# A change to a kernel

A Trainium2 kernel in Tile. Each change is traced through the code before it is run; then its result is given, and at the end why.

## The inputs

From the reference program:

~~~python
D_MODEL = 1024
BATCH = 1
SEQ = 256
DEPTH = 2
MOBA_HEADS = 8
HEAD_DIM = 64
MOBA_BLOCK = 256
MOBA_TOPK = 3
MOBA_Q_CHUNK = 16
MLA_HEADS = 8
MLA_Q_LORA = 384
MLA_KV_LORA = 256
MLA_NOPE = 64
MLA_ROPE = 32
MLA_V = 64
ROPE_THETA = 10000.0
DIFF_HEADS = 4
DIFF_QK = 64
DIFF_V = 2 * DIFF_QK
PLE_DIM = 256
Q_BLOCK = 128
NORM_EPS = 1e-5
NEG = -1e30
MOBA_W = MOBA_HEADS * HEAD_DIM
MLA_W = MLA_HEADS * MLA_V
DIFF_W = DIFF_HEADS * DIFF_V
DIFF_QK_W = DIFF_HEADS * 2 * DIFF_QK
IN_SIZES = (MOBA_W, MOBA_W, MOBA_W, MOBA_W,
            MLA_Q_LORA, MLA_KV_LORA, MLA_ROPE, MLA_W,
            DIFF_QK_W, DIFF_QK_W, DIFF_W, DIFF_W)
IN_WIDTH = sum(IN_SIZES)
N_BRANCH = 3
ALPHA = (2 * DEPTH) ** 0.25
BETA = (8 * DEPTH) ** -0.25
CHUNK = 64
SB_BLOCK = 128
RET_HEADS = 4
RET_DIM = 128
SB_HEADS = 4
SB_DIM = 128
SSM_HEADS = 8
SSM_HEAD_DIM = 64
SSM_STATE = 128
SSM_GROUPS = 2
SSM_CONV = 4
D_FF = 2816
ROPE_BASE = 10000.0
NORM_EPS_2 = 1e-6
N_SUB = 3
RET_W = RET_HEADS * RET_DIM
def setup_inputs(seed=0):
    out = dict(first_inputs(seed))
    for name, value in second_inputs(seed + 1).items():
        if name != "x":
            out[name + "_2"] = value
    return out
def setup_inputs(seed=0):
    import zlib
    import numpy as np
    out = dict(_drawn_inputs(seed))
    spreads = {}
    factors = {'mla_q_norm_g': 8.0, 'mla_kv_norm_g': 8.0, 'diff_subln_g': 8.0, 'b_merge': 8.0}
    for name, (base, spread) in spreads.items():
        noise = np.random.default_rng([zlib.crc32(name.encode()), seed]).standard_normal(out[name].shape)
        drawn = base * np.exp(spread * noise) if base else spread * noise
        out[name] = __import__('jax').numpy.asarray(drawn.astype(out[name].dtype))
    for name, factor in factors.items():
        out[name] = (out[name] * factor).astype(out[name].dtype)
    return out
~~~

## The kernel

This version passes the check below. Parts that the changes do not touch are left out, as marked.

~~~python
import math
from itertools import chain
from contextlib import ExitStack, contextmanager, nullcontext
import numpy as np
import concourse.bass as bass
from concourse import mybir
F32 = mybir.dt.float32
F32R = mybir.dt.float32r
I32 = mybir.dt.int32
AF = mybir.ActivationFunctionType
ALU = mybir.AluOpType
PSUM = bass.MemoryType.PSUM
P = 128
S = 256
D = 1024
NK = D // P
DEPTH = 2
FF = 2816
NF = FF // P
SW = S + 4
ALPHA = (2 * DEPTH) ** 0.25
BIG = 3.0e38
RATE_FIRST = 0.4
RATE_FFN = 0.45
RATE_MIX = 0
RATE_HEADS = 0.1
# ... lines 27 to 32 stand in the diff
    VEC += [
        (f"gq{_l}", 3),
        (f"gkv{_l}", 2),
        (f"subg{_l}", 1),
        (f"bm{_l}", 24),
        (f"lng{_l}", 8),
        (f"lnb{_l}", 8),
        (f"lam{_l}", 256),
        (f"adab{_l}", 72),
        (f"nf1{_l}", 8),
        (f"nmx{_l}", 8),
        (f"nf2{_l}", 8),
        (f"cw{_l}", 32),
        (f"cvb{_l}", 8),
        (f"dsk{_l}", 4),
        (f"gn{_l}", 4),
        (f"ssn{_l}", 4),
# ... lines 50 to 53 left out
VOFF = {}
# ... lines 55 to 61 left out
def tables():
# ... lines 63 to 97 left out
    cc = np.concatenate([np.concatenate([c[16 * g : 16 * g + 16]] * 2) for g in range(4)])
    ss = np.concatenate([np.concatenate([-sn[16 * g : 16 * g + 16], sn[16 * g : 16 * g + 16]]) for g in range(4)])
    t2 = np.concatenate([cc, ss, lt, le] + rt, axis=1)
# ... lines 101 to 107 left out
class Host:
# ... lines 109 to 140 left out
    def unit(self, spec):
        form, key, k0, nk, n0, nn = spec
        m = self.mat(key)
        if form == "n":
            a = m[k0 * P : (k0 + nk) * P, n0 * P : (n0 + nn) * P].reshape(nk, P, nn, P)
            return a.transpose(1, 2, 0, 3).reshape(P, nn * nk * P)
        if form == "v":
            a = m[k0 * P : (k0 + nk) * P, n0 : n0 + nn].reshape(nk, P, nn)
            return a.transpose(1, 0, 2).reshape(P, nk * nn)
        return m[:, n0 * P : (n0 + 1) * P].T
# ... lines 151 to 182 left out
def mix(main, side, at=0.0):
# ... lines 184 to 188 left out
    done = 0
# ... lines 190 to 199 left out
def staged(n, *stages):
    for i in range(n + len(stages) - 1):
        for a, st in enumerate(stages):
            if 0 <= i - a < n:
                st(i - a)
def pipeline(n, *stages):
    seq = []
    for i in range(n + len(stages) - 1):
        for a, f in enumerate(stages):
# ... lines 209 to 212 left out
class Look:
    def __init__(self, gen):
        self.gen, self.q = gen, []
    def more(self, n=1):
        for _ in range(n):
            u = next(self.gen, None)
            if u is not None:
                self.q.append(u)
    def then(self, gen):
        self.gen = chain(self.gen, gen)
    def take(self):
        if not self.q:
            self.more()
        return self.q.pop(0)
    def __next__(self):
        return self.take()
class Builder:
    def __init__(self, tc, wflat, d, out, dry=False):
        self.tc, self.nc = tc, tc.nc
        self.V, self.A, self.T, self.G = tc.nc.vector, tc.nc.scalar, tc.nc.tensor, tc.nc.gpsimd
# ... lines 233 to 247 left out
        self.halves = {}
    def lut(self, grp, *a, **k):
        new = []
        if grp != self.lgrp:
            if grp == "ln":
                new.append(self.A.preload_act_table_set("natural_log_exp_and_others"))
            prev, self.lops, self.lgrp, head = self.lops, [], grp, True
        else:
            prev, head = self.lops[:1], False
        new.append(self.A.activation(*a, **k))
        for b in new:
            for p in prev:
                self.tc.add_manual_dep(
                    b.ins, p.ins.name,
                    mybir.DependencyInfo(mybir.DependencyClass.NoSync, mybir.DependencyReason.DATA),
                    reason="table",
                )
            if head:
                prev = [b]
                head = False
            self.lops.append(b)
# ... lines 269 to 299 left out
    def inorder(self):
        traced = self.nc.cur_bb.bb.instructions
        n = len(traced)
        last = self.chain
        yield
        for i in traced[n:]:
            if i.engine not in ORDERED:
                continue
            if i.engine in last:
                self.tc.add_manual_dep(
                    i, last[i.engine].name,
# ... lines 311 to 313 left out
            last[i.engine] = i
        self.dv = last.get(mybir.EngineType.DVE)
    def after(self, bi):
        return nullcontext() if bi is None else self.tc.issue_after(bi)
    def weights(self, specs):
        i = 0
        while i < len(specs):
            n = self.groups.pop(0) if self.groups else 2
            part = specs[i : i + n]
            i += n
            for spec, r in zip(part, self.fetch(part)):
                w = self.width(spec)
                h = self.wp.tile([P, 1024], F32R, name="wh")
                l = self.wp.tile([P, 1024], F32R, name="wl")
                self.A.activation(h[:, :w], r, AF.Copy)
                self.V.tensor_tensor(l[:, :w], r, h[:, :w].bitcast(F32), op=ALU.subtract)
                if not self.hold:
                    self.credit += self.ada_rate * w / 1024.0
                yield h, l
            if self.credit >= 2.0 and not self.hold:
                self.credit -= 2.0
# ... lines 335 to 347 stand in the diff
        specs = [("n", key, k0, nk, n0 + j, min(per, n0 + nn - n0 - j)) for j in range(0, nn, per)]
        j = 0
        for spec, (h, l) in zip(specs, self.weights(specs)):
            for a in range(spec[5]):
                ps = self.bank()[:, :S]
                for k in range(nk):
                    c = slice((a * nk + k) * P, (a * nk + k + 1) * P)
                    self.mm3(ps, h[:, c], l[:, c], X[k], k == 0, k == nk - 1)
                yield j, ps
                j += 1
    def steps(self, gen, fn):
        it = iter(gen)
        def step():
            j, ps = next(it)
            fn(j, ps)
        return step
    def vsteps(self, key, nk, n0, X, done):
        specs = [("v", key, k, 2, n0, 512) for k in range(0, nk, 2)]
        gen = self.weights(specs)
        st = {}
        def mk(i):
            def step():
                if i == 0:
                    st["ps"] = [self.bank(), self.bank()]
                h, l = next(gen)
                for kk in range(2):
                    k = 2 * i + kk
                    c = slice(kk * 512, kk * 512 + 512)
                    for m in range(2):
                        t = slice(m * P, m * P + P)
                        ps = st["ps"][m]
                        T = self.T
# ... lines 380 to 385 left out
        return [mk(i) for i in range(nk // 2)]
    def nsteps(self, key, k0, nk, n0, nn, X, fn, per=1):
        gen = self.ntiles(key, k0, nk, n0, nn, X, per)
        one = self.steps(gen, fn)
        return [one] * nn
    def vec(self, n, j=0, c=None):
        o, cc = VOFF[n]
        return self.vt[:, o + j : o + j + (cc - j if c is None else c)]
    def act(self, key=None):
        if key is None:
            return self.actw()[:, :S]
        if key in self.halves:
            return self.halves.pop(key)
        t = self.ap2.tile([P, 2 * SW], F32, name="pair")
        self.halves[key] = t[:, S : 2 * S]
        return t[:, :S]
    def actw(self):
# ... lines 403 to 409 stand in the diff
    def split(self, src, scale=None):
        p = self.pair()
        h, l = p[0], p[1]
        if scale is None:
            self.A.activation(h, src, AF.Copy)
            self.V.tensor_tensor(l, src, h.bitcast(F32), op=ALU.subtract)
        else:
            self.A.activation(h, src, AF.Copy, scale=scale)
            self.V.scalar_tensor_tensor(l, src, scale, h.bitcast(F32), op0=ALU.mult, op1=ALU.subtract)
        return p
    def small(self, c):
        return self.sp.tile([P, 8], F32, name="small")[:, :c]
    def rsqrt(self, v, c):
        V = self.V
        y = self.small(c)
        t = self.small(c)
        V.tensor_scalar(y.bitcast(I32), v.bitcast(I32), -0.5, 1597463007.0, op0=ALU.mult, op1=ALU.add)
# ... lines 427 to 432 left out
        V = self.V
# ... lines 434 to 455 left out
    def stat_add(self, cols, part, first, last):
        for m in range(2):
            self.T.matmul(
                cols[m][:, 0:1], part[:, m * P : m * P + P], self.ones[:, 0:1], start=first, stop=last
# ... lines 460 to 474 left out
    def gate2(self, ps, key):
        th = self.act()
        self.lut("exp", th, ps, AF.Tanh, scale=0.5)
        z = self.act(key)
        self.V.scalar_tensor_tensor(z, th, 1.0, ps, op0=ALU.add, op1=ALU.mult)
        return z
    def softmax(self, ps, tab):
        V, A = self.V, self.A
# ... lines 483 to 486 left out
        for i, c in enumerate((slice(0, P), slice(P, 384))):
            V.tensor_tensor_reduce(
                s[:, c], ps[:, c], tab[:, c], scale=1.0, scalar=BIG, op0=ALU.add, op1=ALU.min,
                accum_out=mn[:, i : i + 1],
            )
            self.lut("exp", s[:, c], s[:, c], AF.Exp, scale=-1.0, bias=mn[:, i : i + 1], accum_out=sm[:, i : i + 1])
# ... lines 493 to 495 left out
        ps = self.scb()
# ... lines 497 to 502 left out
    def turned(self, pr):
        T = self.T
# ... lines 505 to 509 left out
        self.A.activation(pt, tp[:, :384], AF.Copy)
        return pt
    def stpv(self, pt, v, c, o):
        T = self.T
        T.matmul(o, v[0][:, c], pt[:, 0:S], start=True, stop=False)
        T.matmul(o[:, P:S], v[1][:, c], pt[:, S:384], start=False, stop=True)
    def stpv2(self, pts, v, c0, o):
        T = self.T
# ... lines 518 to 527 left out
    def ple_mm(self, X, unit, a):
        ps = self.bank()[:, :S]
        for k in range(2):
            c = slice((a * 2 + k) * P, (a * 2 + k + 1) * P)
            self.mm3(ps, unit[0][:, c], unit[1][:, c], X[k], k == 0, k == 1)
        return ps
    def ple_out(self, ps):
        t = self.act("ple")
        self.A.activation(t, ps, AF.Copy, scale=0.5)
# ... lines 537 to 539 left out
    def start(self, done):
# ... lines 541 to 545 left out
        gen = Look(self.weights(specs))
        pw, X, xr, ps = [], [], [], {}
        with self.inorder():
            xp = self.ple_in(0)
            gen.more(3)
            for j in range(NK):
# ... lines 552 to 556 left out
                if j > 0:
                    pw.append(self.ple_out(ps.pop(j - 1)))
# ... lines 559 to 568 left out
            pw.append(self.ple_out(ps.pop(7)))
            prev = None
            for j in range(6):
                out = self.bank()[:, :S]
                for k0, nk in ((0, 2), (2, 2), (4, 4)) if j == 0 else ((0, NK),):
                    wh, wl = gen.take()
                    for k in range(nk):
                        c = slice(k * P, k * P + P)
                        x = X[k0 + k]
                        self.mm3(out, wh[:, c], wl[:, c], x, k0 + k == 0, k0 + k == NK - 1)
                    gen.more()
                if j == 3:
                    self.late.pop(0)()
                if j == 5:
                    self.load_tab("rope", TAB1, "t1")
                if prev is not None:
# ... lines 585 to 588 left out
    def layer1(self, li, begin):
        V, A, T, G = self.V, self.A, self.T, self.G
# ... lines 591 to 596 left out
        def evac(dst, key, scale=None):
            def done(j, ps):
                t = self.act(key)
                if scale is None:
                    A.activation(t, ps, AF.Copy)
                else:
                    A.activation(t, ps, AF.Copy, scale=scale)
# ... lines 604 to 608 left out
        def latdone(j, ps, own=False):
            if j < 5:
                c = ps
                if not own:
                    c = self.act()
                    A.activation(c, ps, AF.Copy)
# ... lines 615 to 625 left out
        def lstat():
            cols = self.tpb()
            for c, qs in ((0, lsq[:3]), (2, lsq[3:])):
                for q in qs[1:]:
                    G.tensor_tensor(qs[0], qs[0], q, op=ALU.add)
# ... lines 631 to 635 left out
        def lspread():
            lt["R"] = self.tpb()
            self.spread(lt["y"], 0, lt["R"][:, 0:S])
            self.spread(lt["y"], 2, lt["R"][:, S : 2 * S])
        def lnorm(j):
            def f():
                R = lt["R"][:, 0:S] if j < 3 else lt["R"][:, S : 2 * S]
                g = self.vec(f"gq{li}", j, 1) if j < 3 else self.vec(f"gkv{li}", j - 3, 1)
                V.scalar_tensor_tensor(lat[j], lat[j], g, R, op0=ALU.mult, op1=ALU.mult)
            return f
        def lsplit(j):
            def f():
                (CQ if j < 3 else CKV).append(self.split(lat[j]))
# ... lines 649 to 652 left out
        def vevac(dst):
            def done(pp):
                for m in range(2):
                    t = self.vp.tile([P, 512], F32, name="vt")
                    if m == 0:
                        A.activation(t, pp[m], AF.Copy)
# ... lines 659 to 667 left out
        if self.late:
            main.insert(6, self.late.pop(0))
# ... lines 670 to 678 left out
        self.lut("exp", ls[:, 0:2], ls[:, 0:2], AF.Exp)
        nlam = self.kq.tile([P, 1], F32, name="nlam")
        V.scalar_tensor_tensor(nlam, ls[:, 1:2], -lam_init, ls[:, 0:1], op0=ALU.add, op1=ALU.subtract)
# ... lines 682 to 687 left out
        def heads64(n, qk, tabf, v, z, ydst):
            st = {}
            def s1(h):
                def f():
                    st[h] = self.softmax(self.scores(*qk(h)), tabf(h))
                return f
            def s2(h):
                def f():
                    s, rc = st.pop(h)
                    V.tensor_scalar(s[:, :P], s[:, :P], rc[:, 0:1], None, op0=ALU.mult)
                    V.tensor_scalar(s[:, P:], s[:, P:], rc[:, 1:2], None, op0=ALU.mult)
                    st[h] = self.turned(s)
                return f
            def s3(h):
                def f():
                    if h % 2 == 0:
                        return
                    o = self.tpb()[:, :S]
                    self.stpv2([st.pop(h - 1), st.pop(h)], v, 64 * (h - 1), o)
                    yt = self.act()
                    V.scalar_tensor_tensor(yt, o, 0.5, z[h // 2], op0=ALU.mult, op1=ALU.mult)
                    ydst.append(self.split(yt))
# ... lines 710 to 725 left out
        def nope(dst, scale):
            def done(j, ps):
                for a in range(2):
                    dst[2 * j + a] = self.act(id(dst))
                    A.activation(dst[2 * j + a][0:64], ps[64 * a : 64 * a + 64], AF.Copy, scale=scale)
# ... lines 731 to 757 left out
            def f():
                r = []
                for c in range(2):
                    sl = slice(64 * c, 64 * c + 64)
                    tb = tab["diff"][:, 384 * h : 384 * h + 384]
                    r.append(self.softmax(self.scores([cq[h][sl]], [ck[h][sl]]), tb))
                dst[h] = r
            return f
        def d2(h):
            def f():
                (s0, r0), (s1, r1) = dst.pop(h)
                rn = self.small(2)
                V.tensor_scalar(rn, r1, nlam, None, op0=ALU.mult)
                for i, c in enumerate((slice(0, P), slice(P, 384))):
                    V.tensor_scalar(s0[:, c], s0[:, c], r0[:, i : i + 1], None, op0=ALU.mult)
                    V.scalar_tensor_tensor(s0[:, c], s1[:, c], rn[:, i : i + 1], s0[:, c], op0=ALU.mult, op1=ALU.add)
                dst[h] = self.turned(s0)
# ... lines 775 to 777 left out
            def f():
                t = self.tokpv(dst.pop(h), cv, slice(P * h, P * h + P))
                self.tokstat(t, dsq, 2 * h)
                do.append(t)
# ... lines 782 to 784 left out
        def gate_steps(br, wkey, last):
            gs = {}
# ... lines 787 to 816 left out
        last = li + 1 == DEPTH
# ... lines 818 to 826 left out
        gen = Look(self.weights(specs))
# ... lines 828 to 836 left out
        def whole(done):
            self.hold = True
            with self.inorder():
                prev = None
                for j in range(17):
                    if 0 < j <= 8:
                        odone(j - 1, prev)
                    elif j > 8:
                        post(j - 9, prev)
                    if 2 <= j <= 8:
                        RS.append(self.split(r[j - 2]))
                    if j == 8:
                        RS.append(self.split(r[7]))
                    if j >= 10:
                        self.lntile(pd, j - 10)
                    if j == 16:
                        self.lntile(pd, 7)
                        break
                    if j == 0:
                        two = self.together(gen, mg, 6)
                    ps = two.pop(0) if two else self.together(gen, mg if j < 8 else RS)[0]
                    if j >= 10 and last:
                        self.lnstat(pd, j - 10)
                    prev = ps
                return self.lnmod(pd, gen) if last else self.lnlayer(pd, gen, xp, done)
        return whole
    def together(self, gen, X, late=None):
# ... lines 864 to 876 left out
    def lnpend(self, li, last):
        V = self.V
        g, b = self.vec(f"lng{li}"), self.vec(f"lnb{li}")
        pd = {"r2": [], "q": [], "acc": {}, "last": last, "g": g, "b": b, "d": []}
        nx = 4 if last else 2
        ex = self.kq.tile([P, NK, 4], F32, name="ex")
        if last:
            nm = self.nm1
            G = self.kp.tile([P, 8], F32, name="mod")
            V.tensor_tensor(G, g, nm["gain"], op=ALU.mult)
            V.tensor_copy(ex[:, :, 0], G)
            V.tensor_tensor(ex[:, :, 1], b, nm["gain"], op=ALU.mult)
            V.tensor_copy(ex[:, :, 2], nm["shift"])
            V.tensor_copy(ex[:, :, 3], nm["shift"])
# ... lines 891 to 904 left out
        else:
            G = g
# ... lines 907 to 910 left out
    def lntile(self, pd, j):
        V, A = self.V, self.A
# ... lines 913 to 942 left out
    def deferred(self, pd, gen, n):
        wh, wl = next(gen)
        ps = self.bank()
        for k in range(NK):
            c = slice(k * P, k * P + P)
            self.mm3(ps[:, :n], wh[:, c], wl[:, c], pd["d"][k], k == 0, k == NK - 1)
        return ps
    def turn(self, cols, n):
# ... lines 951 to 954 left out
        self.A.activation(t[:n, : P * len(cols)], tp[:n, : P * len(cols)], AF.Copy)
        return t
    def columns(self, ps, n):
        cc = self.small(4)
        self.A.activation(cc[:, :n], ps[:, S : S + n], AF.Copy)
        return cc[:, :n]
    def lnvar(self, m, q):
        V = self.V
        v, vh = self.small(2), self.small(2)
        V.tensor_tensor(v, m, m, op=ALU.mult)
        V.tensor_tensor(v, q, v, op=ALU.subtract)
# ... lines 966 to 968 left out
    def spreads(self, ys):
        out = []
        for i, y in enumerate(ys):
            if i % 2 == 0:
                R = self.tpb() if i < 4 else self.scb()
            out.append(R[:, i % 2 * S : i % 2 * S + S])
            self.spread(y, 0, out[i])
        for i, ps in enumerate(out):
            out[i] = self.act()
            self.A.activation(out[i], ps, AF.Copy)
        return out
    def lnlayer(self, pd, gen, xp, done):
        V, A, G = self.V, self.A, self.G
# ... lines 982 to 997 left out
        pd["ev"] = []
        tt, cc, N = {}, {}, [None] * NK
        def n0(j):
            tt[j] = self.act("tt")
            V.tensor_tensor(tt[j], r2[j], R["a"], op=ALU.mult)
        def n1(j):
            G.tensor_tensor(tt[j], tt[j], R["b"], op=ALU.add)
        def n2(j):
            V.tensor_scalar(tt[j], tt[j], pd["g"][:, j : j + 1], pd["b"][:, j : j + 1], op0=ALU.mult, op1=ALU.add)
            N[j] = self.pair()
            A.activation(N[j][0], tt[j], AF.Copy)
        def n3(j):
            V.tensor_tensor(N[j][1], tt[j], N[j][0].bitcast(F32), op=ALU.subtract)
        R = {}
        def ready():
            R["a"], R["b"] = self.spreads([y, ym])
        def turn(j, c):
            cc[j] = c
        def fin(j, ps):
            c = cc.pop(j)
            e = self.act()
            G.tensor_scalar(e, R["b"], c[:, 0:1], c[:, 1:2], op0=ALU.mult, op1=ALU.add)
            t = self.act()
            V.tensor_tensor(t, ps[:, :S], R["a"], op=ALU.mult)
            G.tensor_tensor(t, t, e, op=ALU.add)
            return lambda: done(j, t, True)
        stages = []
        staged(NK, *[lambda j, f=f: stages.append(lambda: f(j)) for f in (n0, n1, n2, n3)])
        self.behind(pd, gen, 6 + 2, 0, 1, ready, turn, fin, stages, 4)
# ... lines 1027 to 1029 left out
    def behind(self, pd, gen, n, at, lag, ready, turn, fin, stages, per):
        ev, todo = pd["ev"], list(stages)
        done = 0
        later = []
        for j in range(min(1, len(ev)), n + lag):
            if len(ev) <= j < n:
                ev.append(self.deferred(pd, gen, S + pd["nx"]))
# ... lines 1037 to 1039 left out
            if 0 < j <= n:
                turn(j - 1, self.columns(ev[j - 1], pd["nx"]))
# ... lines 1042 to 1044 left out
            while j >= at and done <= j - lag:
                f = fin(done, ev[done])
# ... lines 1047 to 1049 left out
            if j > at:
                for f in todo[:per]:
                    f()
                todo = todo[per:]
        for f in todo + later:
            f()
    def lnmod(self, pd, gen):
        V, A, G = self.V, self.A, self.G
        r2, ks, nm = pd["r2"], pd["ks"], self.nm1
        pd["ev"] = [self.deferred(pd, gen, S + 4)]
# ... lines 1060 to 1072 left out
        V.tensor_tensor(w, M, M, op=ALU.mult)
        V.scalar_tensor_tensor(w, w, ks[:, 0:1], S2, op0=ALU.mult, op1=ALU.add)
        V.scalar_tensor_tensor(x, S1, -2.0, M, op0=ALU.mult, op1=ALU.mult)
        V.tensor_tensor(w, w, x, op=ALU.add)
        V.scalar_tensor_tensor(x, M, ks[:, 3:4], S3, op0=ALU.mult, op1=ALU.add)
        V.tensor_tensor(z, w, y, op=ALU.mult)
        V.scalar_tensor_tensor(z, x, 2.0, z, op0=ALU.mult, op1=ALU.add)
        V.tensor_tensor(z, z, y, op=ALU.mult)
# ... lines 1081 to 1087 left out
        V.tensor_tensor(ya, y, r, op=ALU.mult)
        rs = self.kq.tile([P, 2, 4], F32, name="rs")
        V.tensor_tensor(rs[:, :, 0], ym, r, op=ALU.mult)
        V.tensor_copy(rs[:, :, 1], r)
        V.memset(rs[:, :, 2], 1.0)
        R, cc, first, tt, ww, U = {}, {}, [], {}, {}, []
        def ready():
            R["rows"] = self.turn([rs[:, 0, :3], rs[:, 1, :3]], 3)
            R["a"], R["b"], R["r"], R["ar"] = self.spreads([y, ym, r, ya])
        def turn(j, c):
            cc[j] = self.turn([c[:, :3]], 3)
        def fin(j, ps):
            e = self.scb()[:, :S]
            self.pe = self.T.matmul(e, cc.pop(j)[:3, :P], R["rows"][:3, :S], start=True, stop=True)
            t = self.act("first")
            V.tensor_tensor(t, ps[:, :S], R["ar"], op=ALU.mult)
            V.tensor_tensor(t, t, e, op=ALU.add)
            first.append((t, None))
        def n0(j):
            tt[j] = self.act()
            V.tensor_tensor(tt[j], r2[j], R["a"], op=ALU.mult)
        def n1(j):
            G.tensor_tensor(tt[j], tt[j], R["b"], op=ALU.add)
        def n2(j):
            t = ww[j] = self.act("ww")
            A.activation(t, tt[j], AF.Identity, scale=pd["G"][:, j : j + 1], bias=pd["ex"][:, j, 1:2])
            (G if j % 2 < 1 else V).tensor_tensor(t, t, R["r"], op=ALU.mult)
        def n3(j):
            u = self.pair()
            hi, lo = u[0], u[1]
            s = nm["shift"][:, j : j + 1]
            A.activation(hi, ww[j], AF.Identity, bias=s)
            V.scalar_tensor_tensor(lo, ww[j], s, hi.bitcast(F32), op0=ALU.add, op1=ALU.subtract)
            U.append(u)
        stages = []
        staged(NK, *[lambda j, f=f: stages.append(lambda: f(j)) for f in (n0, n1, n2, n3)])
        self.behind(pd, gen, 8, 2, 2, ready, turn, fin, stages, 7)
        g, b = pd["g"], pd["b"]
        h = [tt[j] for j in range(NK)]
        self.late = [
            lambda j=j: A.activation(h[j], h[j], AF.Identity, scale=g[:, j : j + 1], bias=b[:, j : j + 1])
# ... lines 1129 to 1132 left out
        return U, first, h, gen
# ... lines 1134 to 1150 left out
    def accum(self, acc, key, t, j, whole=False):
        if j == 0:
            acc[key] = [t]
        elif j == 1:
            a = self.act()
            self.G.tensor_tensor(a, acc[key][0], t, op=ALU.add)
            acc[key] = [a]
        elif j < 7 or whole:
            self.G.tensor_tensor(acc[key][0], acc[key][0], t, op=ALU.add)
        else:
            acc[key].append(t)
    def rope(self, ps, scale, tab, key=None):
        V, A = self.V, self.A
        q = self.act(key)
        A.activation(q, ps, AF.Copy, scale=scale)
        sh = self.act()
        V.stream_shuffle(sh, q, SWAP)
        self.G.tensor_tensor(sh, sh, tab[:, S : 2 * S], op=ALU.mult)
        V.tensor_tensor(q, q, tab[:, :S], op=ALU.mult)
        V.tensor_tensor(q, q, sh, op=ALU.add)
        return q
    def tokpv(self, pt, v, c):
        T, o = self.T, self.tpb()
# ... lines 1174 to 1177 left out
        self.A.activation(t, o[:, :S], AF.Copy)
# ... lines 1179 to 1186 left out
    def headnorm(self, o, sq, eps, gain, z, ydst):
        V, A, T = self.V, self.A, self.T
        tt = {}
        def stat():
            v = self.small(8)
            V.tensor_scalar(v, sq, 1.0 / P, eps, op0=ALU.mult, op1=ALU.add)
            tt["y"] = self.rsqrt(v, 8)
        def a0(h):
            n = self.act()
            for m in range(2):
                c = slice(m * P, m * P + P)
                A.activation(n[:, c], o[h][:, c], AF.Copy, scale=tt["y"][:, 2 * h + m : 2 * h + m + 1])
# ... lines 1199 to 1202 left out
            tt[h] = self.act()
            V.scalar_tensor_tensor(tt[h], tp, gain(h), z[h], op0=ALU.mult, op1=ALU.mult)
        def a1(h):
            ydst.append(self.split(tt[h]))
# ... lines 1207 to 1212 left out
    def mod(self, l, i, fin=False):
        t = self.kp.tile([P, 8], F32, name="mod")
        base = 144 if fin else 72 * l
        while self.ada_n < base + 8 * i + 8:
            self.ada_pair()
        b = self.vec("fadab") if fin else self.vec(f"adab{l}")
        self.V.tensor_tensor(t, self.adar[:, base + 8 * i : base + 8 * i + 8], b[:, 8 * i : 8 * i + 8], op=ALU.add)
        return t
    def norm(self, kind, l, own=True):
        if kind == "fin":
# ... lines 1223 to 1227 left out
        self.V.scalar_tensor_tensor(g, sc, 1.0, gn, op0=ALU.add, op1=ALU.mult)
        nm = {"shift": sh, "gain": g, "fin": kind == "fin", "acc": {}, "nx": 2}
        if kind != "fin" and own:
            nm["d"] = []
            for j in range(NK):
                hi, lo = self.wide()
                sb = sh[:, j : j + 1]
                self.A.activation(hi[:, S : S + 2], sb.broadcast_to([P, 2]), AF.Copy)
                self.A.activation(lo[:, S : S + 2], hi[:, S : S + 2].bitcast(F32), AF.Identity, scale=-1.0, bias=sb)
                nm["d"].append((hi[:, : S + 2], lo[:, : S + 2]))
        return nm
    def early(self, nm, h, j):
        if not nm["fin"]:
# ... lines 1241 to 1243 left out
        self.accum(nm["acc"], "q", q, j, not nm["fin"])
    def unscaled(self, nm, h, j):
        g = nm["gain"][:, j : j + 1]
        hi, lo = (t[:, :S] for t in nm["d"][j])
        self.A.activation(hi, h[j], AF.Copy, scale=g)
        self.V.scalar_tensor_tensor(lo, h[j], g, hi.bitcast(F32), op0=ALU.mult, op1=ALU.subtract)
    def modhead(self, nm, gen):
        n = S + nm["nx"]
        us = [gen.take() for _ in range(2)]
        nm["ev"] = [self.bank() for _ in us]
        for ks in (range(NK - 1), (NK - 1,)):
            for (wh, wl), ps in zip(us, nm["ev"]):
                for k in ks:
                    c = slice(k * P, k * P + P)
                    self.mm3(ps[:, :n], wh[:, c], wl[:, c], nm["d"][k], k == 0, k == NK - 1)
                if k == 0:
                    gen.more()
            if len(ks) > 1:
                nm["y"] = self.stat2(nm["acc"]["q"], D, 1e-6)
        gen.more(2)
    def modstat(self, nm, gen):
        with self.inorder():
            ev = nm["ev"] + [self.deferred(nm, gen, S + nm["nx"])]
            gen.more()
            R = self.tpb()[:, :S]
            self.spread(nm["y"], 0, R)
# ... lines 1270 to 1279 stand in the diff
            def turn(j, c):
                cc[j] = c
            def fin(j, ps):
# ... lines 1283 to 1304 stand in the diff
    def modlast(self, nm, h):
        V, A = self.V, self.A
        g, shift = nm["gain"], nm["shift"]
        y = self.stat2(nm["acc"]["q"], D, 1e-6)
        R = self.tpb()[:, :S]
        self.spread(y, 0, R)
        tt, uu = {}, {}
        def m0(k):
            tt[k] = self.act()
            V.scalar_tensor_tensor(tt[k], h[k], g[:, k : k + 1], R, op0=ALU.mult, op1=ALU.mult)
        def m1(k):
            uu[k] = self.act()
# ... lines 1317 to 1325 stand in the diff
    def ffn_specs(self, l, w):
        up = [("n", (f"ffn{w}_w{c}_2", l), 0, NK, f, 1) for f in range(NF) for c in "gu"]
        return up + [("n", (f"ffn{w}_wd_2", l), k0, nk, n, 1) for n in range(8) for k0, nk in self.CUT]
    def ffn(self, l, w, i, h, nm, nxt, gen, then):
        V, A = self.V, self.A
        if nm is None:
            U, first, h, gen = h(None)
            self.ada_rate = RATE_FFN
        else:
            self.ada_rate = RATE_UP
            ev, rs = self.modstat(nm, gen)
        if not self.tab:
# ... lines 1338 to 1357 stand in the diff
                V.tensor_tensor(u, pu[:, :S], rs, op=ALU.mult)
# ... lines 1359 to 1367 stand in the diff
            order.remove(f)
# ... lines 1369 to 1386 stand in the diff
            return ps
        self.hold = True
        gen.more(4)
        with self.inorder():
            p0 = up(NF - 2), up(NF - 2)
            gen.more(2)
            p1 = [up(NF - 1)]
            gen.more()
            fin(NF - 2, *p0)
            p1.append(up(NF - 1))
            gen.more()
            p = down(0, lambda: fin(NF - 1, *p1), 1)
        self.hold = False
        self.ada_rate = RATE_DOWN
# ... lines 1401 to 1407 stand in the diff
        self.hold = True
        gen.then(self.weights(then))
        gen.more(4)
        with self.inorder():
            p6 = down(6, None, 1)
            p7 = down(7, lambda: done(6, p6), 1)
            done(7, p7)
            if not nm2["fin"]:
                self.modhead(nm2, gen)
        return nm2, h, gen
    def mixer_specs(self, l):
        return [("n", ("w2", l), 0, NK, j, 1) for j in (16, 17, 18, 19, 40, 20, 21, 22, 23)]
    def mixer(self, l, h, nm, nxt, gen, then):
        V, A, T, G = self.V, self.A, self.T, self.G
        tab = self.tab
        W2 = ("w2", l)
        sq, sk, sv = [], [], []
# ... lines 1425 to 1427 left out
        def evac(dst, scale=1.0):
            def done(j, ps):
                t = self.act(id(dst))
                A.activation(t, ps, AF.Copy, scale=scale)
                dst.append(t)
            return done
        def vevac(dst):
            def done(pp):
                for m in range(2):
                    t = self.vp.tile([P, 512], F32, name="vt")
                    if m == 0:
                        A.activation(t, pp[m], AF.Copy)
# ... lines 1440 to 1447 left out
        def dtdone(t):
# ... lines 1449 to 1452 left out
            self.lut("ln", ea, self.vec(f"alog{l}"), AF.Exp)
# ... lines 1454 to 1458 left out
            self.lut("ln", e, e, AF.Exp, scale=-1.0)
            self.lut("ln", e, e, AF.Ln, bias=1.0)
# ... lines 1461 to 1464 left out
            V.tensor_tensor(dal, da, dah.bitcast(F32), op=ALU.subtract)
        def done(j, t, c):
# ... lines 1467 to 1470 left out
            A.activation(t, t, AF.Identity, bias=c)
# ... lines 1472 to 1476 left out
        U = self.modmix(nm, h, gen, 9, done)
        dtdone(raw[0])
        for s in self.vsteps(W2, NK, 24 * P, U, vevac(sv)):
# ... lines 1480 to 1491 left out
        def tri2(rs):
            ps = self.scb()
            for i, r in enumerate(rs):
                T.matmul(ps[:, 0:384], self.trigr, r, start=i == 0, stop=False)
            for i, r in enumerate(rs):
# ... lines 1497 to 1501 left out
        def b1(hh):
            def f():
                z = st_scores(sq[hh], sk[hh])
                a, k = fs(), fs()
                A.activation(a, z, AF.Abs)
                self.lut("ln", a, a, AF.Exp, scale=-1.0)
                self.lut("ln", a, a, AF.Ln, bias=1.0)
                V.scalar_tensor_tensor(k, z, 0.0, a, op0=ALU.max, op1=ALU.add)
                V.scalar_tensor_tensor(a, z, 0.0, a, op0=ALU.min, op1=ALU.subtract)
                V.tensor_tensor(k, k, LT, op=ALU.mult)
                sbst[hh] = (a, k)
            return f
        def b2(hh):
            def f():
                a, k = sbst.pop(hh)
                tl = tri(k)
                V.tensor_tensor(a, a, tl, op=ALU.subtract)
                self.lut("ln", a, a, AF.Exp)
                V.tensor_tensor(a, a, LT, op=ALU.mult)
                sbst[hh] = a
            return f
        def b3(hh):
            def f():
                o = self.tpb()[:, :S]
                self.stpv(sbst.pop(hh), sv, slice(P * hh, P * hh + P), o)
                YB.append(self.split(o))
# ... lines 1528 to 1530 left out
        def xdone(j, ps):
            pad = self.fp.tile([P, 384], F32, name="fs")
            A.activation(pad[:, 3 : 3 + S], ps, AF.Copy)
            G.memset(pad[:, 0:3], 0.0)
            c = self.act("conv")
            w = lambda i: self.vec(f"cw{l}", 8 * i + j, 1)
            A.activation(c, ps, AF.Identity, scale=w(3), bias=self.vec(f"cvb{l}", j, 1))
# ... lines 1538 to 1543 left out
        def silu(ps, key):
            z = self.act(key)
            self.lut("silu", z, ps, AF.Silu)
            return z
        main = self.nsteps(W2, 0, NK, 32, 8, U, xdone)
# ... lines 1549 to 1552 left out
        def silus(js):
            def f():
                for j in js:
                    xs[j] = silu(conv[j], "xs")
            return f
        def mtok(m):
            def f():
                tp = self.tpb()
                for j in range(4):
                    T.transpose(tp[:, j * P : j * P + P], xs[j][:, m * P : m * P + P], self.ident)
                t = self.vp.tile([P, 512], F32, name="vt")
                V.tensor_tensor(
                    t.rearrange("p (h c) -> p h c", h=8),
                    tp.rearrange("p (h c) -> p h c", h=8),
                    dt[:, m].unsqueeze(2).broadcast_to([P, 8, 64]),
                    op=ALU.mult,
                )
                xdt.append(t)
            return f
        def mcb(g):
            def f():
                ps = st_scores(xs[6 + g], xs[4 + g])
                t = fs()
                V.tensor_tensor(t, ps, LE, op=ALU.mult)
                cbm.append(t)
            return f
        def h0(hh):
            def f():
                rh, rl = (self.fp.tile([P, 384], F32R, name="fs") for _ in range(2))
                for m, c in enumerate((slice(0, S), slice(S, 384))):
                    G.tensor_scalar(rh[:, c], LE[:, c], dah[:, m, hh : hh + 1].bitcast(F32), 1.0, op0=ALU.mult, op1=ALU.mult)
                    A.activation(rl[:, c], LE[:, c], AF.Copy, scale=dal[:, m, hh : hh + 1].bitcast(F32))
                hst[hh] = rh, rl
            return f
        def h1(hh):
            def f():
                e = fs()
                self.lut("exp", e, tri2(hst[hh]), AF.Exp)
                hst[hh] = e
            return f
        ysq, yss = [], []
        def h2(hh):
            def f():
                e = hst.pop(hh)
                V.tensor_tensor(e, e, cbm[hh // 4], op=ALU.mult)
                hst[hh] = e
            return f
        def h3(hh):
            def f():
                if hh % 2 == 0:
                    return
                o = self.tpb()[:, :S]
                self.stpv2([hst.pop(hh - 1), hst.pop(hh)], xdt, 64 * (hh - 1), o)
                j = hh // 2
                t = self.act("yss")
                V.scalar_tensor_tensor(t, xs[j], dsk[:, j : j + 1], o, op0=ALU.mult, op1=ALU.add)
                yss.append(t)
            return f
        def yfin(j):
            def f():
                self.lut("silu", mz[j], mz[j], AF.Silu)
                V.tensor_tensor(yss[j], yss[j], mz[j], op=ALU.mult)
                q = self.act()
                A.activation(q, yss[j], AF.Square)
                if ysq and j < 3:
                    G.tensor_tensor(ysq[0], ysq[0], q, op=ALU.add)
                else:
                    ysq.append(q)
# ... lines 1621 to 1624 left out
        def mspread():
            mf["R"] = self.tpb()[:, :S]
            self.spread(mf["y"], 0, mf["R"])
        def mnorm(j):
            def f():
                V.scalar_tensor_tensor(
                    yss[j], yss[j], self.vec(f"ssn{l}", j, 1), mf["R"], op0=ALU.mult, op1=ALU.mult
                )
            return f
        def msplit(j):
            def f():
                YS.append(self.split(yss[j]))
# ... lines 1637 to 1640 left out
            def f():
                ps = st_scores(rq[hh], rk[hh])
                t = fs()
                V.tensor_tensor(t, ps, tab["ret"][:, 384 * hh : 384 * hh + 384], op=ALU.mult)
                rst[hh] = t
            return f
        def r2(hh):
            def f():
                t = self.tokpv(rst.pop(hh), rv, slice(P * hh, P * hh + P))
                self.tokstat(t, rsq, 2 * hh)
                ro.append(t)
            return f
        main += self.nsteps(W2, 0, NK, 0, 4, U, rdone(rq)) + self.nsteps(W2, 0, NK, 4, 4, U, rdone(rk))
# ... lines 1654 to 1656 left out
        main = self.vsteps(W2, NK, 8 * P, U, vevac(rv)) + self.nsteps(W2, 0, NK, 28, 4, U, evac(mz))
        mix(main, side)
        def gdone(j, ps):
            rg.append(silu(ps, "rg"))
        side = [yfin(0), yfin(1), r1(0), yfin(2), yfin(3), r1(1), r2(0), r1(2), r2(1), r1(3), mstat, r2(2), r2(3)]
        self.ada_rate = RATE_GATE
        mix(self.nsteps(W2, 0, NK, 12, 4, U, gdone), side)
        side = self.headnorm(ro, rsq, 1e-6, lambda hh: gn[:, hh : hh + 1], rg, YR)
        early = [mspread, mnorm(0), mnorm(1), msplit(0), side[0], mnorm(2), msplit(1), mnorm(3), msplit(2), msplit(3)]
        nm2 = self.norm(*nxt)
        coef = self.kp.tile([P, 8], F32, name="mod")
        V.tensor_scalar(coef, self.mod(l, 5), 1.0, None, op0=ALU.add)
        done = self.resid(h, nm2, coef)
        key = ("w_out_2", l)
        specs = [("n", key, k0, 4, n, 2) for k0 in (4, 8, 0) for n in (0, 2)]
        for n, both in ((4, 0), (4, 1), (5, 0), (6, 0), (6, 1), (7, 0)):
            specs.append(("n", key, 0, 4, n, 2) if both else ("n", key, 4, 8, n, 1))
        gen = Look(self.weights(specs + then))
        pp, uu = {}, {}
        def part(n, Y, first=False, last=False):
            def f():
                if first:
                    pp[n] = self.bank()[:, :S]
                if n % 2 == 0:
                    uu[n // 2] = gen.take()
                wh, wl = uu[n // 2]
                for k in range(4):
                    c = slice((n % 2 * 4 + k) * P, (n % 2 * 4 + k + 1) * P)
                    self.mm3(pp[n], wh[:, c], wl[:, c], Y[k], first and k == 0, last and k == 3)
            return f
        def wide(n):
            wh, wl = gen.take()
            pp[n] = self.bank()[:, :S]
            Y2 = YB + YS
            for k in range(8):
                c = slice(k * P, k * P + P)
                self.mm3(pp[n], wh[:, c], wl[:, c], Y2[k], k == 0, False)
# ... lines 1694 to 1700 left out
        with self.inorder():
# ... lines 1702 to 1710 left out
            self.modhead(nm2, gen)
        return nm2, gen
    def build(self):
        tc, nc, d = self.tc, self.nc, self.d
        V, A = self.V, self.A
        with ExitStack() as st:
# ... lines 1717 to 1721 left out
            self.ap2 = pool("ap2", BUFS["pair"])
# ... lines 1723 to 1754 left out
            for l in range(DEPTH):
                nm, h, gen = self.ffn(l, 1, 0, h, nm, ("nmx", l), gen, self.mixer_specs(l))
                nm, gen = self.mixer(l, h, nm, ("nf2", l), gen, self.ffn_specs(l, 2))
                last = l + 1 == DEPTH
# ... lines 1759 to 1814 left out
~~~

## The check

Each version is built for the chip and then run in the instruction-level simulator with its race detector on. The run must end, and the outputs must be finite and agree with the reference within bounds. A version can fail by a data race, a semaphore race, a deadlock, NaN or inf, wrong values, a read of memory that it has not written, or a refusal by the build. The simulator fills memory that was never written with NaN and refuses most reads of bytes that still belong to an earlier tile. Tile gives a tile its slot at its first write; tiles of one tag take their slots in the order in which the code first writes them, while other ready work may be reordered; a deadlock over slots is found when the kernel is built.

## Change 1, to the kernel above

~~~diff
--- before.py
+++ after.py
@@ -27,6 +27,7 @@
 RATE_GATE = 0.6
 RATE_UP = 0.45
 RATE_DOWN = 0.5
+DEFER = 12
 SWAP = [(i + 16) % 32 for i in range(32)]
 VEC = []
 for _l in range(DEPTH):
@@ -335,13 +336,13 @@
                 self.ada_pair()
     def mm3(self, ps, wh, wl, x, first, last):
         T = self.T
-        if len(x) > 2:
-            T.matmul(ps, wl, x[0], start=first, stop=False)
-            self.pe = T.matmul(ps, wh, x[0], start=False, stop=False); self.pe = T.matmul(ps, wh, x[1], start=False, stop=last)
-            return
         T.matmul(ps, wh, x[0], start=first, stop=False)
         T.matmul(ps, wh, x[1], start=False, stop=False)
         self.pe = T.matmul(ps, wl, x[0], start=False, stop=last)
+    def mm2(self, ps, wh, wl, x, first, last):
+        T = self.T
+        T.matmul(ps, wh, x[2], start=first, stop=False)
+        self.pe = T.matmul(ps[:, S:], wl, x[0], start=False, stop=last)
     def bank(self):
         return self.pm.tile([P, 512], F32, name="mm")
     def ntiles(self, key, k0, nk, n0, nn, X, per=1):
@@ -403,7 +404,7 @@
         return self.ap.tile([P, SW], F32, name="act")
     def pair(self):
         t = self.ap2.tile([P, 2 * SW], F32R, name="pair")[:, : 2 * S]
-        return t[:, :S], t[:, S:], t.rearrange("p (a b) -> p a b", a=2)
+        return t[:, :S], t[:, S:], t
     def wide(self):
         t = self.ap2.tile([P, 2 * SW], F32R, name="pair")
         return t[:, :SW], t[:, SW:]
@@ -1270,10 +1271,27 @@
             r = self.act()
             self.A.activation(r, R, AF.Copy)
         return ev, r
+    def modded(self, nm, h, R, U):
+        V, A, G = self.V, self.A, self.G
+        g, shift, tt = nm["gain"], nm["shift"], {}
+        def n0(k):
+            tt[k] = self.act()
+            if k % 2 < 1:
+                A.activation(tt[k], h[k], AF.Copy, scale=g[:, k : k + 1])
+                G.tensor_tensor(tt[k], tt[k], R["r"], op=ALU.mult)
+            else:
+                V.scalar_tensor_tensor(tt[k], h[k], g[:, k : k + 1], R["r"], op0=ALU.mult, op1=ALU.mult)
+        def n1(k):
+            U.append(self.pair())
+            A.activation(U[k][0], tt[k], AF.Identity, bias=shift[:, k : k + 1])
+        def n2(k):
+            V.scalar_tensor_tensor(
+                U[k][1], tt[k], shift[:, k : k + 1], U[k][0].bitcast(F32), op0=ALU.add, op1=ALU.subtract
+            )
+        return n0, n1, n2
     def modmix(self, nm, h, gen, n, done):
-        V, A, G = self.V, self.A, self.G
-        g, shift = nm["gain"], nm["shift"]
-        R, cc, tt, U = {}, {}, {}, []
+        V = self.V
+        R, cc, U = {}, {}, []
         with self.inorder():
             def ready():
                 R["r"], = self.spreads([nm["y"]])
@@ -1283,22 +1301,8 @@
                 t = self.act(None if j == 4 else ("sqk", j < 4))
                 V.tensor_tensor(t, ps[:, :S], R["r"], op=ALU.mult)
                 done(j, t, cc.pop(j)[:, 0:1])
-            def n0(k):
-                tt[k] = self.act()
-                if k % 2 < 1:
-                    A.activation(tt[k], h[k], AF.Copy, scale=g[:, k : k + 1])
-                    G.tensor_tensor(tt[k], tt[k], R["r"], op=ALU.mult)
-                else:
-                    V.scalar_tensor_tensor(tt[k], h[k], g[:, k : k + 1], R["r"], op0=ALU.mult, op1=ALU.mult)
-            def n1(k):
-                U.append(self.pair())
-                A.activation(U[k][0], tt[k], AF.Identity, bias=shift[:, k : k + 1])
-            def n2(k):
-                V.scalar_tensor_tensor(
-                    U[k][1], tt[k], shift[:, k : k + 1], U[k][0].bitcast(F32), op0=ALU.add, op1=ALU.subtract
-                )
             stages = []
-            staged(NK, *[lambda j, f=f: stages.append(lambda: f(j)) for f in (n0, n1, n2)])
+            staged(NK, *[lambda j, f=f: stages.append(lambda: f(j)) for f in self.modded(nm, h, R, U)])
             self.behind(nm, gen, n, 2, 2, ready, turn, fin, stages, 3)
         self.hold = False
         return U
@@ -1317,9 +1321,12 @@
             A.activation(uu[k], tt[k], AF.Identity, bias=shift[:, k : k + 1])
         staged(NK, m0, m1)
         return [uu[k] for k in range(NK)]
-    def resid(self, h, nm, coef):
+    def resid(self, h, nm, coef, halves=1):
         def done(j, ps):
-            self.V.scalar_tensor_tensor(h[j], ps, coef[:, j : j + 1], h[j], op0=ALU.mult, op1=ALU.add)
+            for a in range(halves):
+                self.V.scalar_tensor_tensor(
+                    h[j], ps[:, a * S : a * S + S], coef[:, j : j + 1], h[j], op0=ALU.mult, op1=ALU.add
+                )
             self.early(nm, h, j)
         return done
     CUT = ((0, 8), (8, 8), (16, 6))
@@ -1338,20 +1345,30 @@
             for n, _ in TAB2:
                 self.load_tab(n, TAB2, "t2")
         gs = [None] * NF
-        def tile():
+        n = [0]
+        lots = 0 if nm is None else DEFER
+        def up(f):
+            n[0] += 1
+            if n[0] <= lots:
+                return ev.pop(0) if ev else self.deferred(nm, gen, S + nm["nx"])
+            if f < skip:
+                return first.pop(0)[0]
             wh, wl = gen.take()
-            ps = self.bank()[:, :S]
+            ps = self.bank()
             for k in range(NK):
                 c = slice(k * P, k * P + P)
-                self.mm3(ps, wh[:, c], wl[:, c], U[k], k == 0, k == NK - 1)
+                self.mm2(ps, wh[:, c], wl[:, c], U[k], k == 0, k == NK - 1)
             return ps
-        def up(f):
-            if nm is not None:
-                return ev.pop(0) if ev else self.deferred(nm, gen, S + nm["nx"])
-            return first.pop(0)[0] if f < skip else tile()
-        def fin(f, pg, pu):
+        def whole(ps):
+            if ps.shape[-1] == S:
+                return ps
             t = self.act()
-            if nm is not None:
+            A.activation(t, ps[:, S:], AF.Copy)
+            V.tensor_tensor(t, t, ps[:, :S], op=ALU.add)
+            return t
+        def fin(f, pg, pu, turned=False):
+            t = self.act()
+            if turned:
                 c = [self.columns(p, 1) for p in (pg, pu)]
                 u = self.act()
                 V.tensor_tensor(t, pg[:, :S], rs, op=ALU.mult)
@@ -1359,9 +1376,14 @@
                 self.lut("silu", t, t, AF.Silu, bias=c[0])
                 V.scalar_tensor_tensor(t, u, c[1], t, op0=ALU.add, op1=ALU.mult)
             else:
-                self.lut("silu", t, pg, AF.Silu)
-                V.tensor_tensor(t, t, pu, op=ALU.mult)
+                self.lut("silu", t, whole(pg), AF.Silu)
+                V.tensor_tensor(t, t, whole(pu), op=ALU.mult)
             gs[f] = self.split(t)
+        todo = []
+        if nm is not None:
+            U = []
+            stages = self.modded(nm, h, {"r": rs}, U)
+            staged(NK, *[lambda j, f=f: todo.append(lambda: f(j)) for f in stages])
         order = list(range(NF - 2))
         skip = len(first) // 2 if nm is None else 0
         for f in range(skip):
@@ -1369,18 +1391,22 @@
         for f in range(skip):
             order.insert(2 * f + 1, f)
         for a, f in enumerate(order):
-            fin(f, up(f), up(f))
-            if a == 1:
+            pg, pu = up(f), up(f)
+            fin(f, pg, pu, n[0] <= lots)
+            for g in todo[:6]:
+                g()
+            todo = todo[6:]
+            if not todo and a > 0:
                 self.hold = False
             if self.late and a >= 2 * skip:
                 self.late.pop(0)()
         def down(n, behind=None, ahead=0):
-            ps = self.bank()[:, :S]
+            ps = self.bank()
             for k0, nk in self.CUT:
                 wh, wl = gen.take()
                 for k in range(nk):
                     c = slice(k * P, k * P + P)
-                    self.mm3(ps, wh[:, c], wl[:, c], gs[k0 + k], k0 + k == 0, k0 + k == NF - 1)
+                    self.mm2(ps, wh[:, c], wl[:, c], gs[k0 + k], k0 + k == 0, k0 + k == NF - 1)
                 if k0 == 0 and behind:
                     behind()
                 gen.more(ahead)
@@ -1401,7 +1427,7 @@
         nm2 = self.norm(*nxt)
         coef = self.kp.tile([P, 8], F32, name="mod")
         V.tensor_scalar(coef, self.mod(l, i + 2), 1.0, 0.5, op0=ALU.add, op1=ALU.mult)
-        done = self.resid(h, nm2, coef)
+        done = self.resid(h, nm2, coef, 2)
         done(0, p)
         for n in range(1, 6):
             done(n, down(n))
~~~

### Trace

1. The hunks in order.
- `DEFER = 12` is a new constant.
- `mm3` loses its three-element branch. `mm2` is new: one matmul over `x[2]` into all of `ps`, one over `x[0]` into `ps[:, S:]`.
- `pair` returns the flat `t` (512 columns of the "pair" tag) as its third element.
- `modded` is lifted out of `modmix`; it uses tags "act" and "pair".
- `resid` gains `halves`.
- `ffn` runs its first 12 up tiles in deferred form and the rest from a newly built `U` through `mm2`. New there are `whole`, a `turned` flag, `todo` and a later release of `hold`.
- `down` uses the full bank, and `done` is built with `halves=2`.

2. Is `x[2]` the width `mm2` needs? `self.ap2.tile([P, 2 * SW], F32R, name="pair")[:, : 2 * S]` gives 512 columns of a 520-column tile, contiguous, high half then low half. `bank()` is [128, 512] F32, which is 2048 bytes, one bank. The Trainium skill's TensorE page puts the moving limit at 128×512 and the output at one bank. The shapes meet exactly.

3. Does the accumulation arithmetic hold? For k=0, `T.matmul(ps, wh, x[2], start=first, stop=False)` clears the bank's bits and writes 512 columns: wh·hi on the left, wh·lo on the right. Then `T.matmul(ps[:, S:], wl, x[0], start=False, stop=last)` adds wl·hi to the right half, whose bits were just set. At k=3 both add. At k=7 the second carries `stop`. The sum of the halves is wh·hi + wh·lo + wl·hi, the same three terms as `mm3`. In `down`, `first` holds only at k0+k=0 and `last` only at 21, so one group spans all three `CUT` pieces.

4. The left half never sees `stop=True`. Does that matter? The Trainium skill's PSUM page says `last_mm` behaves as 0x0 with no observable effect. `stpv` also closes its group with `o[:, P:S]` alone. No fault follows.

5. Which callers reach `mm2` with a two-element x? The `gs` entries come from `split`, which returns the whole `p`. `U` comes from `self.pair()` in `modded`, or in `lnmod` through `u = self.pair()` and `U.append(u)`. All have three elements. `nm["d"]` holds two-element tuples and goes through `deferred` and `modhead`, which call `mm3`. `mm3` reads only `x[0]` and `x[1]`, so three-element callers still work. Uses of the old 3-D view in omitted lines cannot be checked.

6. Is the whole of `x[2]` written first? `split` writes `h` on ScalarE and `l` on VectorE. `modded` writes `U[k][0]` in `n1` and `U[k][1]` in `n2`. Both halves are in one tile, so Tile orders the matmul behind both.

7. Is `U` complete when `up` first needs it? `staged(8, ...)` with three stages gives 24 closures. Six run after each `fin`: 6, 12, 18, 24 by a=3. Calls n=1..12 happen in a=0..5, so the first `mm2` call is n=13 at a=6. The closures bind `f` by default argument and `j` by call. The list is filled before `todo = todo[6:]` rebinds it. `U.append` runs for k=0..7 in order, and each `n2(k)` follows its `n1(k)` in the staging.

8. Do deferred and direct tiles get the right `fin`? At a=5, n is 12 and `n[0] <= lots` is true for both gate and up tiles; at a=6, n is 14 and it is false. Since 12 is even, no pair straddles. `modstat` returns 3 evacuated tiles, so 9 further `deferred` calls use weights in spec order. The two trailing `fin` calls default to `turned=False`, and their tiles come from `mm2`.

9. The `nm is None` path: `lots` is 0, n starts at 1, so it falls to `if f < skip`. `first` holds 8 entries and `skip` is 4, consumed two per f. Those are `act("first")` slices of width 256, so `whole` returns them unchanged; bank tiles have width 512 and are summed. `todo` is empty, so `self.hold = False` runs from a=1, as it did before at a=1.

10. Does the name `n` clash? `for n, _ in TAB2` precedes `n = [0]`. `down(n, ...)` has its own parameter. `for n in range(1, 6)` rebinds it to an integer, but every `up` call comes earlier. `skip` is assigned before the first call. In `modmix`, the dropped `A`, `G`, `g`, `shift` and `tt` have no remaining printed use there; `fin` uses `V`, which stays.

11. Are `h`, gain, shift and `rs` right inside `modded`? `unscaled` only read `h`; `resid` changes it in `down`, after all uses. U is h·g·r + shift, matching `d`, rs and the shift columns of the deferred form. Gain and shift live longer, in the "mod" tag, but the next such tiles appear at `norm(*nxt)`, after `modded` has been issued, as `modmix` already keeps them for the mixer.

12. Could pair slots deadlock? Formerly `d` (8) stayed until the last up tile beside up to 22 `gs` entries: 30. Now `d` ends at n=12. Until then there are at most 8 + 8 + 6 = 22. At the end, `U` 8 plus 22 is again 30. `BUFS` is left out, but this peak does not rise.

13. "act" slots: `whole` adds one short-lived tile per operand, and `modded` about three. The order is t1 (copy), t (silu), t2, each reader following without waiting on a later tile. Banks held in the closing `inorder` block are as before: p0 two, p1 one, then one more up tile and `down`. The "act" count is unseen, a small residual risk.

14. Operand legality: `V.tensor_tensor(t, t, ps[:, :S], op=ALU.add)` has one PSUM input, as has each half of `resid`. GpSimd in `modded` touches only SBUF tiles; `rs` is the SBUF copy of `R`. ScalarE and VectorE reads of one bank in `whole` are ordered through `t`.

15. `resid` with `halves=2` adds coef·left then coef·right to `h[j]`, then calls `early`. The mixer keeps `halves=1` with 256-column tiles. `hold` lasting to a=3 only lowers credit; `while self.ada_n < base + 8 * i + 8` makes up the difference.

16. Weighing: no fault found. The riskiest new access is the 512-wide read of `x[2]` for `U` at n=13, closed by `for g in todo[:6]` finishing at a=3. What remains is unseen slot counts. The forecast is a pass.

Verdict before the run: it passes the check (chance of passing: 87 in 100).

### Result

The version passed the check. It also gave the right result on a Trainium2 chip.

## Why change 1 passed

A near version was refused by the build:

~~~text
AssertionError: tensor_tensor: in0 and in1 cannot both be in PSUM; an instruction reads at most one non-scalar input from PSUM (copy one to SBUF first)
  line 1781, in build: nm, h, gen = self.ffn(l, 1, 0, h, nm, ("nmx", l), gen, self.mixer_specs(l))
  line 1394, in ffn: fin(f, pg, pu, n[0] <= lots)
  line 1378, in fin: self.lut("silu", t, whole(pg), AF.Silu)
  line 1366, in whole: V.tensor_tensor(t, ps[:, :S], ps[:, S:], op=ALU.add)
~~~

From that version to this one:

~~~diff
--- before.py
+++ after.py
@@ -1364,5 +1364,6 @@
                 return ps
             t = self.act()
-            V.tensor_tensor(t, ps[:, :S], ps[:, S:], op=ALU.add)
+            A.activation(t, ps[:, S:], AF.Copy)
+            V.tensor_tensor(t, t, ps[:, :S], op=ALU.add)
             return t
         def fin(f, pg, pu, turned=False):
~~~

The change spreads each up product that `mm2` makes over a 512-column bank: `mm2` leaves wh·hi on the left, wh·lo + wl·hi on the right. The halves must then be added, and this is where it could most easily break, since both lie in PSUM. `A.activation(t, ps[:, S:], AF.Copy)` moves the right half to SBUF, so `V.tensor_tensor(t, t, ps[:, :S], op=ALU.add)` has one PSUM input. ScalarE's write of `t` also orders its read of the bank before VectorE's.

The near version had `V.tensor_tensor(t, ps[:, :S], ps[:, S:], op=ALU.add)`. The build refused it at that line: `in0 and in1 cannot both be in PSUM`. The deciding rule is in that message, and the Trainium skill's PSUM page agrees: given two PSUM tensor inputs, VectorE reads the second as zeros and reports no error. If built, it would likely have kept only wh·hi on a chip (not run).

`resid` meets the same rule with two instructions: each takes one half of `ps`, with `h[j]` in SBUF. Order holds too: `todo` has 24 closures, six per trip, so `U` is complete at a=3, before the first `mm2` up tile at n=13, a=6.

The trace in hindsight. The forecast was right. Step 14 decided it: one PSUM input in `whole` and in each half of `resid`, the point on which the near version was refused. Steps 3 and 7 close the sum and the first use of `U`.

Step 12 is false in "beside up to 22 `gs` entries: 30" and "`U` 8 plus 22 is again 30". The last up tile is issued before `fin(NF - 1, *p1)`, so 21 entries stand then: 8 + 21 = 29 of those tiles, before and after the change. A count of 30 comes later, when `norm(*nxt)` makes eight `wide` tiles beside 22 entries. Step 8 counts the three tiles of `modstat` rightly but is wrong to call them evacuated: they are PSUM banks from `modhead` and `deferred`, which `fin` still reads.

Steps 12 and 13 rested on left-out `BUFS`, and step 5 on omitted uses of the old view; the passing build and run settle these doubts. The chip run settles the result there.

To carry over. When a matmul change leaves partial sums in two halves of one PSUM bank, check at every consumer that each VectorE instruction takes at most one tensor input from PSUM, with the other half copied to SBUF first or added in a separate instruction.
